# A change to a kernel

A Trainium2 kernel in Tile for eight cores. Each change is traced through the code before it is run; then its result is given, and at the end why.

## The inputs

From the reference program:

~~~python
D_MODEL = 1024
BATCH = 1
SEQ = 512
DEPTH = 2
MEM_LEN = 256
GRID_W = 64
CHUNK = 128
Q_BLOCK = 128
EPS = 1e-6
GM_GROUPS = 4
GM_GROUP_DIM = 128
GM_WIDTH = GM_GROUPS * GM_GROUP_DIM
HEAD_DIM = 64
N_Q_HEADS = 8
N_KV_HEADS = 2
Q_PER_KV = N_Q_HEADS // N_KV_HEADS
ATT_WIDTH = N_Q_HEADS * HEAD_DIM
KV_WIDTH = N_KV_HEADS * HEAD_DIM
ROPE_THETA = 10000.0
MIX_WIDTH = GM_WIDTH + ATT_WIDTH
IN_WIDTH = 2 * GM_WIDTH + ATT_WIDTH + 2 * KV_WIDTH
SPLITS = (GM_WIDTH, 2 * GM_WIDTH, 2 * GM_WIDTH + ATT_WIDTH, 2 * GM_WIDTH + ATT_WIDTH + KV_WIDTH)
X_HEADS = 4
X_HEAD_DIM = D_MODEL // X_HEADS
N_EXPERTS = 16
EC_FACTOR = 2
EXPERT_FF = 1024
kernel_name = 'hybrid_gmlp_gqa_ec_encoder'
_drawn_inputs = setup_float32
def setup_float32(seed: int = 0) -> dict:
    key = jax.random.key(0)
    ks = jax.random.split(key, 24)
    def nrm(k, shape, scale):
        return jax.random.normal(k, shape, jnp.float32) * scale
    def gain(k, shape):
        return 1.0 + 0.05 * jax.random.normal(k, shape, jnp.float32)
    L, D = DEPTH, D_MODEL
    return {
        'x': nrm(ks[0], (BATCH, SEQ, D), 1.0),
        'mem': nrm(ks[1], (BATCH, MEM_LEN, D), 1.0),
        'mix_norm_g': gain(ks[2], (L, D)),
        'w_in': nrm(ks[3], (L, D, IN_WIDTH), D ** -0.5),
        'gm_v_norm_g': gain(ks[4], (L, GM_WIDTH)),
        'gm_w_s': nrm(ks[5], (L, GM_GROUPS, CHUNK, CHUNK), CHUNK ** -0.5),
        'gm_b_s': gain(ks[6], (L, GM_GROUPS, CHUNK)),
        'q_norm_g': gain(ks[7], (L, HEAD_DIM)),
        'k_norm_g': gain(ks[8], (L, HEAD_DIM)),
        'branch_norm_g': gain(ks[9], (L, 2, GM_WIDTH)),
        'w_out': nrm(ks[10], (L, MIX_WIDTH, D), MIX_WIDTH ** -0.5),
        'xattn_norm_g': gain(ks[11], (L, D)),
        'mem_norm_g': gain(ks[12], (D,)),
        'xattn_w_q': nrm(ks[13], (L, D, D), D ** -0.5),
        'xattn_w_kv': nrm(ks[14], (L, D, 2 * D), D ** -0.5),
        'xattn_w_o': nrm(ks[15], (L, D, D), D ** -0.5),
        'ffn_norm_g': gain(ks[16], (L, D)),
        'w_router': nrm(ks[17], (L, D, N_EXPERTS), D ** -0.5),
        'w_gate': nrm(ks[18], (L, N_EXPERTS, D, EXPERT_FF), D ** -0.5),
        'w_up': nrm(ks[19], (L, N_EXPERTS, D, EXPERT_FF), D ** -0.5),
        'w_down': nrm(ks[20], (L, N_EXPERTS, EXPERT_FF, D), EXPERT_FF ** -0.5),
        'final_norm_g': gain(ks[21], (D,)),
    }
def setup_float32(seed=0):
    import zlib
    import numpy as np
    out = dict(_drawn_inputs(seed))
    spreads = {}
    factors = {'xattn_norm_g': 5.971, 'mem_norm_g': 5.861, 'ffn_norm_g': 2.703}
    for name, (base, spread) in spreads.items():
        noise = np.random.default_rng([zlib.crc32(name.encode()), seed]).standard_normal(out[name].shape)
        drawn = base * np.exp(spread * noise) if base else spread * noise
        out[name] = jnp.asarray(drawn.astype(out[name].dtype))
    for name, factor in factors.items():
        out[name] = (out[name] * factor).astype(out[name].dtype)
    return out
def setup_inputs():
    return {k: jnp.asarray(v).astype(jnp.bfloat16) for k, v in setup_float32(0).items()}
~~~

## The kernel

This version passes the check below. Parts that the changes do not touch are left out, as marked.

~~~python
import math
import numpy as np
import concourse.bass as bass
import concourse.tile as tile
from concourse import mybir
D = mybir.dt
F32, F16, BF, F32R = D.float32, D.float16, D.bfloat16, D.float32r
A = mybir.ActivationFunctionType
O = mybir.AluOpType
AX = mybir.AxisListType
G = [list(range(8))]
EPS = 1e-6
P = 128
EXP_SET = "natural_log_exp_and_others"
def input_shard_spec():
    c = ("core_a", "core_b", "hbm")
    return {
        "x": (None, c, None),
        "gm_w_s": (None, None, "hbm", None),
        "gm_b_s": (None, None, "hbm"),
        "w_gate": (None, c, None, None),
        "w_up": (None, c, None, None),
        "w_down": (None, c, None, None),
    }
def _tables():
# ... lines 26 to 30 left out
    C = np.repeat(cs, 2, axis=1).T
    S = np.repeat(sn, 2, axis=1).T.copy()
    S[0::2] *= -1
    rope = np.concatenate([np.tile(C, (2, 1)), np.tile(S, (2, 1))], 1).astype(np.float32)
# ... lines 35 to 38 left out
    i2 = np.tile(np.eye(64, dtype=np.float32), (2, 1))
    u = np.tile(np.triu(np.ones((64, 64), np.float32), 1), (2, 1))
    it = np.tile(np.arange(64, dtype=np.float32), 2)[:, None]
    cst = np.concatenate([ident, perm, blk, i2, u, it], 1).astype(np.float32)
    return rope, cst
def kernel(tc, ins, outs):
# ... lines 45 to 47 left out
    cst_d = nc.inline_tensor(cst_np, name="cst_tab")
    V, S, T, Q = nc.vector, nc.scalar, nc.tensor, nc.sync
    st = {"set": None, "pre": None, "since": []}
    def nosync(frm, to):
        tc.add_manual_dep(frm.ins, to.ins.name, mybir.DependencyInfo(mybir.DependencyClass.NoSync, mybir.DependencyReason.DATA), reason="act table order")
    def use_set(name):
        if st["set"] == name:
            return
        p = S.preload_act_table_set(name)
        for i in st["since"]:
            nosync(p, i)
        if st["pre"] is not None:
            nosync(p, st["pre"])
        st.update(set=name, pre=p, since=[])
    def act(out, in_, func, **kw):
        need = {A.Ln: EXP_SET, A.Exp: EXP_SET, A.Gelu_apprx_tanh: "gelu_apprx_tanh_and_others", A.Silu: "silu_and_others"}.get(func)
        if need:
            use_set(need)
        i = S.activation(out, in_, func, **kw)
        if need:
            nosync(i, st["pre"])
            st["since"].append(i)
        return i
    def mm(out, lhsT, rhs, start, stop, skip=False, **kw):
        return T.matmul(out, lhsT, rhs, start=start, stop=stop, skip_group_check=skip, **kw)
    with (
        tc.sbuf_pool(name="cst", bufs=1) as cp,
        tc.sbuf_pool(name="wts", bufs=1) as wp,
        tc.sbuf_pool(name="exch", bufs=1) as xp,
        tc.sbuf_pool(name="work", bufs=1) as kp,
        tc.psum_pool(name="ps", bufs=8) as pp,
    ):
        pid = nc.partition_id()
        def ps(shape, dtype=F32):
            return pp.tile(shape, dtype, tag="ps", name="ps")
        def wk(shape, dtype, tag, bufs=1):
            return kp.tile(shape, dtype, tag=tag, name=tag, bufs=bufs)
        use_set(EXP_SET)
        x_in = wk([64, 1024], BF, "vt")
        Q.dma_start(out=x_in[:], in_=ins["x"][0, :, :])
        cst = cp.tile([P, 513], F32, name="cst")
        S.dma_start(out=cst[:], in_=cst_d[:, :])
        mem_in = wk([P, 2, 1024], BF, "pt0")
        Q.dma_start(out=mem_in[:], in_=ins["mem"][0].rearrange("(c p) f -> p c f", p=128))
        rope = cp.tile([P, 2, 64], F32, name="rope")
        rope_src = rope_d[:, :].rearrange("p (a t) -> p a t", a=2)
        gls = [cp.tile([64, 128], BF, name="gl0"), cp.tile([64, 128], BF, name="gl1")]
        rows, nrow = {}, [0, 0]
        def gload(name, i, n, eng, parts):
            rows[name] = (i, nrow[i])
            for lo, hi, c0, c1, src, v in parts:
                o = gls[i][nrow[i] + lo : nrow[i] + hi, c0:c1]
                eng.dma_start(out=o if v is None else o.rearrange(v[0], **v[1]), in_=src)
            nrow[i] += n
        def rowsof(ap):
            return ap.rearrange("l (c p) -> (l c) p", p=128)
        gload("mix", 0, 16, S, [(0, 16, 0, 128, rowsof(ins["mix_norm_g"][:, :]), None)])
        gload("mem", 0, 8, S, [(0, 8, 0, 128, ins["mem_norm_g"][:].rearrange("(c p) -> c p", p=128), None)])
        for nm, key in (("qn", "q_norm_g"), ("kn", "k_norm_g")):
            src = ins[key][:, :].unsqueeze(1).broadcast_to([2, 2, 64])
            gload(nm, 0, 2, S, [(0, 2, 0, 128, src, ("l (s p) -> l s p", {"s": 2}))])
        gp = nc.gpsimd
        gp.dma_start(out=rope[:], in_=rope_src[:, :, bass.ds(pid * 64, 64)])
        gload("gv", 0, 8, gp, [(0, 8, 0, 128, rowsof(ins["gm_v_norm_g"][:, :]), None)])
        bn = ins["branch_norm_g"]
        gload("bg", 0, 8, gp, [(4 * l, 4 * l + 4, 0, 128, bn[l, 0, :].rearrange("(c p) -> c p", p=128), None) for l in range(2)])
        gload("ba", 0, 8, gp, [(4 * l, 4 * l + 4, 0, 128, bn[l, 1, :].rearrange("(s c p) -> c s p", s=2, p=64), ("c (s p) -> c s p", {"s": 2})) for l in range(2)])
        gload("xat", 1, 16, gp, [(0, 16, 0, 128, rowsof(ins["xattn_norm_g"][:, :]), None)])
        gload("ffn", 1, 16, gp, [(0, 16, 0, 128, rowsof(ins["ffn_norm_g"][:, :]), None)])
        gload("fin", 1, 8, gp, [(0, 8, 0, 128, ins["final_norm_g"][:].rearrange("(c p) -> c p", p=128), None)])
        NB = 5
        W, todo = {}, []
        def grab(src, n=1024):
            t = wp.tile([P, 8, 1024], BF, tag="w", name="w", bufs=NB)
            for k in range(8):
                Q.dma_start(out=t[:, k, 0:n], in_=src[:, k, :])
            return t
        def kp_(v):
            return v.rearrange("(k p) n -> p k n", p=128)
        def load_out(l):
            t = wp.tile([P, 8, 1024], BF, tag="w", name="w", bufs=NB)
            src = ins["w_out"][l]
            for k in range(4):
                Q.dma_start(out=t[:, k, :], in_=kp_(src)[:, k, :])
            v = src[512:1024, :].rearrange("(s c p) n -> s p c n", s=2, p=64)
            for s in range(2):
                for c in range(2):
                    Q.dma_start(out=t[s * 64 : s * 64 + 64, 4 + 2 * c : 6 + 2 * c, :], in_=v[s][:, 2 * c : 2 * c + 2, :])
            return t
        def load_kv(l):
            t = wp.tile([P, 8, 256], BF, tag="wkv", name="wkv")
            v = ins["xattn_w_kv"][l].rearrange("(k p) (s n) -> p k s n", p=128, s=2)
            for s in range(2):
                Q.dma_start(out=t[:, :, s * 128 : s * 128 + 128], in_=v[:, :, s, bass.ds(pid * 128, 128)])
            return t
        for l in range(2):
            todo += [
                (("qkv", l), lambda l=l: grab(kp_(ins["w_in"][l])[:, :, 1024:1792], n=768)),
                (("uv", l), lambda l=l: grab(kp_(ins["w_in"][l])[:, :, 0:1024])),
                (("out", l), lambda l=l: load_out(l)),
                (("q", l), lambda l=l: grab(kp_(ins["xattn_w_q"][l]))),
                (("o", l), lambda l=l: grab(kp_(ins["xattn_w_o"][l]))),
            ]
            for nm, e in (("w_gate", 0), ("w_up", 0), ("w_gate", 1), ("w_up", 1), ("w_down", 0), ("w_down", 1)):
                todo.append(((nm, e, l), lambda nm=nm, e=e, l=l: grab(kp_(ins[nm][l, e]))))
        def more(n=1):
            for _ in range(n):
                if todo:
                    key, f = todo.pop(0)
                    W[key] = f()
        more(1)
        wkv0 = load_kv(0)
        more(1)
        ws = wk([64, 8, 128], BF, "vp")
        gp.dma_start(out=ws[:], in_=ins["gm_w_s"][:, :, :, :].rearrange("l g i j -> i (l g) j"))
        bs = cp.tile([P, 8, 64], BF, name="bs")
        gp.dma_start(out=bs[:], in_=ins["gm_b_s"][:, :, :].rearrange("l g i -> (l g i)").unsqueeze(0).broadcast_to([P, 512]))
        wr = cp.tile([P, 16, 16], BF, name="wr")
        gp.dma_start(out=wr[:], in_=ins["w_router"][:, :, :].rearrange("l (k p) e -> p (l k) e", p=128))
        more(3)
        id32, blk32 = cst[:, 0:128], cst[:, 256:384]
        i2, upper, iota = cst[:, 384:448], cst[:, 448:512], cst[:, 512:513]
        def const(dtype, src, m, a, name, n=P):
            t = cp.tile([P, n], dtype, name=name)
            V.tensor_scalar(t[:], src[:, 0:n], m, a, op0=O.mult, op1=O.add)
            return t
        idbf = const(BF, id32, 1.0, 0.0, "idbf")
        o1024 = const(F32R, id32, 0.0, 1.0 / 1024, "o1024")
        b64r = const(F32R, blk32, 1.0 / 64, 0.0, "b64r")
        eps = cp.tile([P, 1], F32, name="eps")
        V.memset(eps[:], EPS)
        xT = cp.tile([P, 8, 64], F32, name="xT")
        xps = ps([P, 8, 64], BF)
        for c in range(8):
            T.transpose(xps[:, c, :], x_in[:, c * 128 : c * 128 + 128], idbf[0:64, 0:64])
        V.tensor_copy(xT[:], xps[:])
        gT = [cp.tile([P, 64], F32, name=f"gT{i}") for i in range(2)]
        def gains(i):
            n = nrow[i]
            gps = ps([P, 64], BF)
            T.transpose(gps[:, 0:n], gls[i][0:n, :], idbf[0:n, 0:n])
            V.tensor_copy(gT[i][:, 0:n], gps[:, 0:n])
        gains(0)
        def gain(name, l, n):
            i, a = rows[name]
            return gT[i][:, a + l * n : a + l * n + n]
        def consts2():
            r = {}
            r["id16"] = const(F16, id32, 1.0, 0.0, "id16")
            r["one32"] = const(F32, id32, 0.0, 1.0, "one32", n=64)
            r["blkb"] = const(BF, blk32, 1.0, 0.0, "blkb")
            r["o512"] = const(F32R, id32, 0.0, 1.0 / 512, "o512")
            r["negb"] = const(BF, id32, 0.0, -1.0, "negb")
            r["one16"] = const(F16, id32, 0.0, 1.0, "one16")
            wps = ps([P, 8, 64], BF)
            for i in range(8):
                T.transpose(wps[:, i, :], ws[:, i, :], idbf[0:64, 0:64])
            r["wst"] = cp.tile([P, 8, 64], BF, name="wst")
            V.tensor_copy(r["wst"][:], wps[:])
            return r
        km = [[xp.tile([P, 8, 256], F16, name=f"km{l}{i}") for i in range(2 - l)] for l in range(2)]
        vm = [xp.tile([P, 8, 2, 128], F16, name=f"vm{l}") for l in range(2)]
        ac = [xp.tile([P, 8], F32, name=f"ac{l}") for l in range(2)]
        def exchange(stream, *parts):
            outs_ = [p[0] for p in parts]
            with tc.collective(replica_groups=G, shared_outs=outs_, sems=len(parts), stream=stream) as cc:
                incs = [cc.remote_dma_broadcast_einops(dst, src, remote_sem=s_, **kw) for s_, (dst, src, kw) in zip(cc.sems, parts)]
                for s_, inc, dst in zip(cc.sems, incs, outs_):
                    cc.wait_inc(s_, inc, acquire=[dst])
        def rstd_of(pst, n, tag):
            ln = wk([P, n], F32, tag + "ln")
            act(ln[:], pst, A.Ln, bias=eps[:])
            rs = wk([P, n], F32, tag)
            act(rs[:], ln[:], A.Exp, scale=-0.5)
            return rs
        def col_stats(src, nch, ones):
            sq = wk([P, nch, 64], F32R, "sq", bufs=2)
            S.activation(sq[:], src, A.Square)
            pst = ps([P, 64])
            for c in range(nch):
                mm(pst[:], ones[:], sq[:, c, :], c == 0, c == nch - 1)
            return pst
        def bc(ap, n):
            return ap.unsqueeze(1).broadcast_to([ap.shape[0], n, ap.shape[-1]])
        def gb(g, n=64):
            return g.unsqueeze(2).broadcast_to([g.shape[0], g.shape[1], n])
        def scaled(src, g, nch, ns, tag):
            if ns == 1:
                h = wk([P, nch, 64], F16, tag + "h")
                for a in range(0, nch, 4):
                    V.tensor_tensor(h[:, a : a + 4, :], src[:, a : a + 4, :], gb(g[:, a : a + 4]), op=O.mult)
                return [h]
            xg = wk([P, nch, 64], F32, "xg")
            hi = wk([P, nch, 64], F16, tag + "h")
            lo = wk([P, nch, 64], F16, tag + "l")
            for a in range(0, nch, 4):
                z = slice(a, a + 4)
                V.tensor_tensor(xg[:, z, :], src[:, z, :], gb(g[:, z]), op=O.mult)
                V.tensor_copy(hi[:, z, :], xg[:, z, :])
            for a in range(0, nch, 4):
                z = slice(a, a + 4)
                V.tensor_tensor(lo[:, z, :], xg[:, z, :], hi[:, z, :], op=O.subtract)
            return [hi, lo]
        def split2(src, shape, tag):
            hi, lo = wk(shape, F16, tag), wk(shape, F16, tag + "l")
            V.tensor_copy(hi[:], src)
            V.tensor_tensor(lo[:], src, hi[:], op=O.subtract)
            return [hi, lo]
        def proj(out, lhs, hs, nk=8):
            n = nk * len(hs)
            i = 0
            for h in hs:
                for k in range(nk):
                    mm(out, lhs(k), h[:, k, :], i == 0, i == n - 1)
                    i += 1
        def proj_bank(out, nm, lhs, hs, ks, off=0):
            n = len(hs) * nm * len(ks)
            i = 0
            for h in hs:
                for m in range(nm):
                    for k in ks:
                        mm(out[:, m, :], lhs(m, k), h[:, k - off, :], i == 0, i == n - 1, True)
                        i += 1
        def memory_norm():
            mh = xp.tile([P, 2, 8, 256], F16, tag="x3", name="mh")
            g = gain("mem", 0, 8)
            pst = ps([P, 256])
            for b in range(2):
                pt = ps([P, 4, 2, 128], BF)
                for f in range(4):
                    for c in range(2):
                        fc = b * 4 + f
                        T.transpose(pt[:, f, c, :], mem_in[:, c, fc * 128 : fc * 128 + 128], idbf[:])
                ptv = pt[:].rearrange("p f c n -> p f (c n)")
                sq = wk([P, 4, 256], F32R, "pt1")
                S.activation(sq[:], ptv, A.Square)
                for f in range(4):
                    fc = b * 4 + f
                    mm(pst[:], o1024[:], sq[:, f, :], fc == 0, fc == 7)
                    S.activation(mh[:, 0, fc, :], ptv[:, f, :], A.Copy, scale=g[:, fc : fc + 1])
                    V.scalar_tensor_tensor(mh[:, 1, fc, :], ptv[:, f, :], g[:, fc : fc + 1], mh[:, 0, fc, :], op0=O.mult, op1=O.subtract)
            mrs = rstd_of(pst[:], 256, "mrs")
            pT = ps([P, 2, 128])
            for c in range(2):
                T.transpose(pT[:, c, :], mrs[:, c * 128 : c * 128 + 128], id32)
            mcol = wk([P, 2], F32, "mcol")
            V.tensor_copy(mcol[:], pT[:, :, 0])
            return mh, mrs, mcol
        def memory_kv(l, wkv, mem):
            mh, mrs, mcol = mem
            nh = 2 if l == 0 else 1
            pk = ps([P, 256])
            n = 8 * nh
            for i in range(n):
                mm(pk[:], wkv[:, i % 8, 0:128], mh[:, i // 8, i % 8, :], i == 0, i == n - 1)
            pv = ps([P, 2, 128])
            for c in range(2):
                for i in range(n):
                    mm(pv[:, c, :], mh[:, i // 8, i % 8, c * 128 : c * 128 + 128], wkv[:, i % 8, 128:256], i == 0, i == n - 1)
            if l == 0:
                k32 = wk([P, 256], F32, "rz")
                V.tensor_tensor(k32[:], pk[:], mrs[:], op=O.mult)
                ks = split2(k32[:], [P, 256], "ks")
            else:
                ks = [wk([P, 256], F16, "ks")]
                V.tensor_tensor(ks[0][:], pk[:], mrs[:], op=O.mult)
            vs = wk([P, 2, 128], F16, "vs")
            for c in range(2):
                S.activation(vs[:, c, :], pv[:, c, :], A.Copy, scale=mcol[:, c : c + 1])
            exchange("mem", *[(km[l][i][:], ks[i][:], {"repeat": "R p f -> S p R f"}) for i in range(2 - l)], (vm[l][:], vs[:], {"repeat": "R p c f -> S p R c f"}))
        def layer(l, mid):
            ns = 2 if l == 0 else 1
            AT = F32 if l == 0 else F16
# ... lines 321 to 353 left out
            vva = xp.tile([P, 512], AT, tag="vva", name="vva")
            kva = [xp.tile([P, 512], F16, tag=f"kva{i}", name="kva") for i in range(ns)]
# ... lines 356 to 377 left out
            pgv = ps([P, 4, 64])
            proj_bank(pgv, 4, lambda m, k: wB[:, k, 512 + m * 128 : 640 + m * 128], hs, range(8))
            pgu = ps([P, 4, 64])
            proj_bank(pgu, 4, lambda m, k: wB[:, k, m * 128 : m * 128 + 128], hs, range(8))
            gv = wk([P, 4, 64], F32, "gv")
            V.tensor_tensor(gv[:], pgv[:], bc(rs[:], 4), op=O.mult)
            gu = wk([P, 4, 64], F32, "gu")
            V.tensor_tensor(gu[:], pgu[:], bc(rs[:], 4), op=O.mult)
            act(gv[:], gv[:], A.Gelu_apprx_tanh)
            act(gu[:], gu[:], A.Gelu_apprx_tanh)
            if l == 0:
                C.update(consts2())
                gains(1)
            pgs = col_stats(gv[:], 4, C["o512"])
            rv = rstd_of(pgs[:], 64, "rsv")
            vn = wk([P, 4, 64], AT, "vn")
            V.tensor_tensor(vn[:], gv[:], bc(rv[:], 4), op=O.mult)
            va = xp.tile([P, 8, 256], AT, tag="x1", name="va")
            exchange("va", (va[:], vn[:].rearrange("p g t -> p (g t)"), {"repeat": "R p f -> S p R f"}))
            more(2)
            mid(0)
            ka = kva
            idA = id32 if l == 0 else C["id16"][:]
            pvt = ps([P, 4, 128], AT)
            for j in range(4):
                T.transpose(pvt[:, j, :], vva[:, j * 128 : j * 128 + 128], idA)
            vt = wk([P, 4, 128], AT, "vt")
            V.tensor_copy(vt[:], pvt[:])
            mx = wk([P, 4], BF, "mx")
            dg = wk([P, 4, 128], BF, "dg")
            pt = [wk([P, 4, 256], AT, f"pt{kv}") for kv in range(2)]
            for i in range(2):
                for kv in range(2):
                    h0 = kv * 64
                    sp = ps([P, 512])
# ... lines 413 to 416 left out
            for jp in range(2):
                for kv in range(2):
                    h0 = kv * 64
                    sT = ps([P, 2, 256])
                    for jj in range(2):
                        j = jp * 2 + jj
                        for n, (ki, qi) in enumerate(((0, 0), (0, 1), (1, 0))[: 2 * ns - 1]):
                            mm(sT[:, jj, :], ka[ki][h0 : h0 + 64, j * 128 : j * 128 + 128], qf[qi][h0 : h0 + 64, :, :], jj == 0 and n == 0, False, True)
                    for jj in range(2):
                        for i in range(2):
                            mm(sT[:, jj, i * 128 : i * 128 + 128], C["negb"][:], dg[:, kv * 2 + i, :], False, jj == 1 and i == 1, True)
                    act(pt[kv][:, jp * 2 : jp * 2 + 2, :], sT[:], A.Exp, scale=0.125)
            vp = wk([P, 4, 2, 64], AT, "vp")
            V.tensor_copy(vp[:].rearrange("p g r t -> p r g t"), va[:, bass.ds((pid // 2) * 2, 2), :].rearrange("p r (g t) -> p r g t", g=4))
            pv2 = ps([P, 4, 128], AT)
            for g in range(4):
                T.transpose(pv2[:, g, :], vp[:, g, :, :], idA)
            vs = [wk([P, 4, 128], F16, f"vtk{i}") for i in range(ns)]
            V.tensor_copy(vs[0][:], pv2[:])
            if ns == 2:
                V.tensor_tensor(vs[1][:], pv2[:], vs[0][:], op=O.subtract)
            pmx = ps([P, 4, 64])
            for g in range(4):
                for i, v in enumerate(vs):
                    mm(pmx[:, g, :], v[:, g, :], C["wst"][:, l * 4 + g, :], i == 0, i == ns - 1)
            gm = wk([P, 4, 64], F32, "gm")
            V.tensor_tensor(gm[:], pmx[:], gb(gain("gv", l, 4)), op=O.mult)
            V.tensor_tensor(gm[:], gm[:], bs[:, l * 4 : l * 4 + 4, :], op=O.add)
            V.tensor_tensor(gm[:], gm[:], gu[:], op=O.mult)
            def branch(src, g, k0, tag):
                pb = col_stats(src[:], 4, C["o512"])
                hb = scaled(src, g, 4, ns, "mg" + tag)
                rb = rstd_of(pb[:], 64, "rb" + tag)
                pw = ps([P, 8, 64])
                proj_bank(pw, 8, lambda m, k: W["out", l][:, k, m * 128 : m * 128 + 128], hb, range(k0, k0 + 4), off=k0)
                u = wk([P, 8, 64], F32, "xg")
                V.tensor_tensor(u[:], pw[:], bc(rb[:], 8), op=O.mult)
                V.tensor_tensor(xT[:], xT[:], u[:], op=O.add)
            branch(gm, gain("bg", l, 4), 0, "g")
            po = ps([P, 256])
            pz = ps([P, 256])
            on = C["one32"][:] if l == 0 else C["one16"][:, 0:64]
            for dst, lw in ((pz, lambda j, h: on), (po, lambda j, h: vt[:, j, h : h + 64])):
                for j in range(4):
                    for kv in range(2):
                        h0 = kv * 64
                        mm(dst[h0 : h0 + 64, :], lw(j, h0), pt[kv][:, j, :], j == 0, j == 3)
            rz = wk([P, 256], F32, "rz")
            act(rz[:], pz[:], A.Ln)
            act(rz[:], rz[:], A.Exp, scale=-1.0)
            at = wk([P, 4, 64], F32, "at")
            V.tensor_tensor(at[:].rearrange("p c t -> p (c t)"), po[:], rz[:], op=O.mult)
            branch(at, gain("ba", l, 4), 4, "a")
            more()
            pst = col_stats(xT[:], 8, o1024)
            hs = scaled(xT, gain("xat", l, 8), 8, ns, "h")
            rs = rstd_of(pst[:], 64, "rsx")
            pq2 = ps([P, 8, 64])
            proj_bank(pq2, 8, lambda m, k: W["q", l][:, k, m * 128 : m * 128 + 128], hs, range(8))
            more()
            if ns == 1:
                q2 = [wk([P, 8, 64], F16, "q2")]
                V.tensor_tensor(q2[0][:], pq2[:], bc(rs[:], 8), op=O.mult)
            else:
                q32 = wk([P, 8, 64], F32, "xg")
# ... lines 482 to 527 left out
            def token_stats():
                sqd = wk([P, 8, 128], F32R, "pt1")
                S.activation(sqd[:, :, 0:64], xT[:], A.Square)
                gp.tensor_tensor(sqd[:, :, 64:128], xT[:], xT[:], op=O.mult)
                pcol = ps([P, 2])
                for k in range(8):
                    mm(pcol[:], sqd[:, k, :], o1024[:, 0:2], k == 0, k == 7)
                return rstd_of(pcol[:, 0:1], 1, "rst")
            def token_major(h, dtype, rcol, idt, tag):
                pht = ps([64, 1024], dtype)
                for c in range(8):
                    T.transpose(pht[:, c * 128 : c * 128 + 128], h[:, c, :], idt)
                ht = wk([64, 1024], dtype, tag)
                V.tensor_scalar(ht[:, 0:512], pht[:, 0:512], rcol[0:64, :], None, op0=O.mult)
                S.activation(ht[:, 512:1024], pht[:, 512:1024], A.Copy, scale=rcol[0:64, :])
                return ht
# ... lines 544 to 551 left out
            nmx = wk([P, 1], F32, "nmx")
            V.tensor_reduce(nmx[:], plg[:], axis=AX.X, op=O.max, negate=True)
            V.tensor_tensor(nmx[:], nmx[:], rcol[:], op=O.mult)
            ex = wk([P, 16], F32, "ex")
            sm = wk([P, 1], F32, "sm")
            act(ex[:], plg[:], A.Exp, scale=rcol[:], bias=nmx[:], accum_out=sm[:])
            V.reciprocal(sm[:], sm[:])
            af = wk([P, 8], F32, f"af{l}")
            ev = ex[:].rearrange("p (s e) -> p e s", e=2)
            for o in range(2):
                V.tensor_scalar(af[o * 64 : o * 64 + 64, :], ev[o * 64 : o * 64 + 64, o, :], sm[o * 64 : o * 64 + 64, :], None, op0=O.mult)
            exchange("ac", (ac[l][:], af[:], {"rearrange": "R p S -> S p R"}))
            ht = token_major(hs[0], F16, rcol, C["id16"][:], "vp")
            ha = xp.tile([P, 4, 1024], F16, tag="x2", name="ha")
            exchange("ha", (ha[:], ht[:], {"repeat": "R (j p) f -> S (R p) j f", "sizes": {"j": 4, "p": 16}}))
            acl = ac[l]
            da = wk([P, 8, 64], F32, "qg")
            V.tensor_tensor(da[:], bc(i2, 8), gb(acl[:]), op=O.mult)
            par = ps([P, 512])
            mm(par[:], blk32, da[:].rearrange("p r t -> p (r t)"), True, True)
            ar = wk([P, 512], F32, "qt1")
            S.copy(ar[:], par[:])
            prk = ps([P, 512])
            for R in range(8):
                gt = wk([P, 512], BF, "gt", bufs=4)
                c1 = 64 * R + 64
                V.tensor_scalar(gt[:, 0:c1], ar[:, 0:c1], acl[:, R : R + 1], None, op0=O.is_lt)
                if R < 7:
                    V.tensor_scalar(gt[:, c1:512], ar[:, c1:512], acl[:, R : R + 1], None, op0=O.is_le)
                eq = wk([P, 64], BF, "eq", bufs=4)
                V.scalar_tensor_tensor(eq[:], ar[:, c1 - 64 : c1], acl[:, R : R + 1], upper, op0=O.is_equal, op1=O.mult)
                mm(prk[:], C["blkb"][:], gt[:], R == 0, False, True)
                mm(prk[:, c1 - 64 : c1], C["blkb"][:], eq[:], False, R == 7, True)
            dt_ = wk([P, 512], F16, "gu")
            V.tensor_scalar(dt_[:].rearrange("p (j r q) -> p r j q", j=4, r=8), prk[:].rearrange("p (r j q) -> p r j q", j=4, r=8), iota, None, op0=O.is_equal)
            pdd = ps([P, 4, 128], F16)
            for j in range(4):
                T.transpose(pdd[:, j, :], dt_[:, j * 128 : j * 128 + 128], C["id16"][:])
            dd = wk([P, 4, 128], F16, "gv")
            V.tensor_copy(dd[:], pdd[:])
            xs = wk([P, 8, 128], F16, "vt")
            for hf in range(2):
                pxs = ps([P, 4, 128])
                for c in range(4):
                    dc = hf * 4 + c
                    for j in range(4):
                        mm(pxs[:, c, :], ha[:, j, dc * 128 : dc * 128 + 128], dd[:, j, :], j == 0, j == 3)
                (V.tensor_copy if hf == 0 else S.copy)(xs[:, hf * 4 : hf * 4 + 4, :], pxs[:])
            gsc = wk([P, 512], F32, "qt2")
            gate = wk([P, 1], F32, "gate")
            V.scalar_tensor_tensor(gsc[:], prk[:], iota, ar[:], op0=O.is_equal, op1=O.mult, accum_out=gate[:])
            z = wk([P, 8, 128], F16, "pt1")
            for e in range(2):
                pa_, pu_ = ps([P, 8, 64]), ps([P, 8, 64])
                for dst, w in ((pa_, W["w_gate", e, l]), (pu_, W["w_up", e, l])):
                    proj_bank(dst, 8, lambda m, k: w[:, k, m * 128 : m * 128 + 128], [xs[:, :, e * 64 : e * 64 + 64]], range(8))
                more(2)
                sl = wk([P, 8, 64], F32, "sl")
                act(sl[:], pa_[:], A.Silu)
                V.tensor_tensor(z[:, :, e * 64 : e * 64 + 64], sl[:], pu_[:], op=O.mult)
            y = wk([P, 1024], F16, "pt0")
            pa = xp.tile([P, 2, 8, 256], F16, tag="x1", name="pa")
            pt_ = xp.tile([P, 2, 8, 4, 64], F16, tag="x3", name="pt_")
            for n in range(2):
                py = ps([P, 512])
                for k in range(8):
                    for e in range(2):
                        mm(py[e * 64 : e * 64 + 64, :], z[:, k, e * 64 : e * 64 + 64], W["w_down", e, l][:, k, n * 512 : n * 512 + 512], k == 0, k == 7)
                V.tensor_scalar(y[:, n * 512 : n * 512 + 256], py[:, 0:256], gate[:], None, op0=O.mult)
                S.activation(y[:, n * 512 + 256 : n * 512 + 512], py[:, 256:512], A.Copy, scale=gate[:])
                for c4 in range(4):
# ... lines 623 to 625 left out
                    (V.tensor_copy if c % 2 == 0 else S.copy)(pt_[:, n, :, c4, :], pc[:].rearrange("p (s t) -> p s t", s=8))
            more(2)
            exchange("pa", *[(pa[:, n], pt_[:, n].rearrange("p s c t -> p (s c t)"), {"rearrange": "R p (S f) -> S p R f"}) for n in range(2)])
            psum = ps([P, 512])
            for n in range(2):
                for R in range(8):
                    mm(psum[:, n * 256 : n * 256 + 256], C["id16"][:], pa[:, n, R, :], R == 0, R == 7)
                V.tensor_tensor(xT[:, 4 * n : 4 * n + 4, :], xT[:, 4 * n : 4 * n + 4, :], psum[:, n * 256 : n * 256 + 256].rearrange("p (c t) -> p c t", c=4), op=O.add)
        C, TS, M = {}, {}, {}
        def mid0(i):
            if i == 0:
                M["m"] = memory_norm()
                memory_kv(0, wkv0, M["m"])
                M["w"] = load_kv(1)
                memory_kv(1, M["w"], M["m"])
        layer(0, mid0)
        layer(1, lambda i: None)
        yo = wk([P, 8, 64], F32, "xg")
        V.tensor_tensor(yo[:], xT[:], gb(gain("fin", 0, 8)), op=O.mult)
        rcol = TS["stats"]()
        pht = [ps([64, 512]) for _ in range(2)]
        ysb = wk([64, 1024], BF, "vp")
        oa = wp.tile([64, 2, 8, 512], BF, tag="w", name="w", bufs=NB)
        for n in range(2):
# ... lines 650 to 658 left out
~~~

## The check

Each version is built for the chip and then run in the instruction-level simulator with its race detector on. The run must end, and the outputs must be finite and agree with the reference within bounds. A version can fail by a data race, a semaphore race, a deadlock, NaN or inf, wrong values, a read of memory that it has not written, or a refusal by the build. The simulator fills memory that was never written with NaN and refuses most reads of bytes that still belong to an earlier tile. Tile gives a tile its slot at its first write; tiles of one tag take their slots in the order in which the code first writes them, while other ready work may be reordered; a deadlock over slots is found when the kernel is built.

## Change 1, to the kernel above

~~~diff
--- before.py
+++ after.py
@@ -5,6 +5,7 @@
 from concourse import mybir
 D = mybir.dt
 F32, F16, BF, F32R = D.float32, D.float16, D.bfloat16, D.float32r
+I32 = D.int32
 A = mybir.ActivationFunctionType
 O = mybir.AluOpType
 AX = mybir.AxisListType
@@ -86,13 +87,10 @@
         x_in = wk([64, 1024], BF, "vt")
         Q.dma_start(out=x_in[:], in_=ins["x"][0, :, :])
         cst = cp.tile([P, 513], F32, name="cst")
-        S.dma_start(out=cst[:], in_=cst_d[:, :])
-        mem_in = wk([P, 2, 1024], BF, "pt0")
-        Q.dma_start(out=mem_in[:], in_=ins["mem"][0].rearrange("(c p) f -> p c f", p=128))
         rope = cp.tile([P, 2, 64], F32, name="rope")
         rope_src = rope_d[:, :].rearrange("p (a t) -> p a t", a=2)
-        gls = [cp.tile([64, 128], BF, name="gl0"), cp.tile([64, 128], BF, name="gl1")]
-        rows, nrow = {}, [0, 0]
+        gls = [cp.tile([64, 128], BF, name=f"gl{i}") for i in range(3)]
+        rows, nrow = {}, [0, 0, 0]
         def gload(name, i, n, eng, parts):
             rows[name] = (i, nrow[i])
             for lo, hi, c0, c1, src, v in parts:
@@ -102,25 +100,33 @@
         def rowsof(ap):
             return ap.rearrange("l (c p) -> (l c) p", p=128)
         gload("mix", 0, 16, S, [(0, 16, 0, 128, rowsof(ins["mix_norm_g"][:, :]), None)])
-        gload("mem", 0, 8, S, [(0, 8, 0, 128, ins["mem_norm_g"][:].rearrange("(c p) -> c p", p=128), None)])
+        S.dma_start(out=cst[:], in_=cst_d[:, :])
         for nm, key in (("qn", "q_norm_g"), ("kn", "k_norm_g")):
             src = ins[key][:, :].unsqueeze(1).broadcast_to([2, 2, 64])
-            gload(nm, 0, 2, S, [(0, 2, 0, 128, src, ("l (s p) -> l s p", {"s": 2}))])
+            gload(nm, 1, 2, S, [(0, 2, 0, 128, src, ("l (s p) -> l s p", {"s": 2}))])
         gp = nc.gpsimd
         gp.dma_start(out=rope[:], in_=rope_src[:, :, bass.ds(pid * 64, 64)])
-        gload("gv", 0, 8, gp, [(0, 8, 0, 128, rowsof(ins["gm_v_norm_g"][:, :]), None)])
+        gload("mem", 1, 8, gp, [(0, 8, 0, 128, ins["mem_norm_g"][:].rearrange("(c p) -> c p", p=128), None)])
+        gload("gv", 1, 8, gp, [(0, 8, 0, 128, rowsof(ins["gm_v_norm_g"][:, :]), None)])
         bn = ins["branch_norm_g"]
-        gload("bg", 0, 8, gp, [(4 * l, 4 * l + 4, 0, 128, bn[l, 0, :].rearrange("(c p) -> c p", p=128), None) for l in range(2)])
-        gload("ba", 0, 8, gp, [(4 * l, 4 * l + 4, 0, 128, bn[l, 1, :].rearrange("(s c p) -> c s p", s=2, p=64), ("c (s p) -> c s p", {"s": 2})) for l in range(2)])
-        gload("xat", 1, 16, gp, [(0, 16, 0, 128, rowsof(ins["xattn_norm_g"][:, :]), None)])
-        gload("ffn", 1, 16, gp, [(0, 16, 0, 128, rowsof(ins["ffn_norm_g"][:, :]), None)])
-        gload("fin", 1, 8, gp, [(0, 8, 0, 128, ins["final_norm_g"][:].rearrange("(c p) -> c p", p=128), None)])
+        gload("bg", 1, 8, gp, [(4 * l, 4 * l + 4, 0, 128, bn[l, 0, :].rearrange("(c p) -> c p", p=128), None) for l in range(2)])
+        gload("ba", 1, 8, gp, [(4 * l, 4 * l + 4, 0, 128, bn[l, 1, :].rearrange("(s c p) -> c s p", s=2, p=64), ("c (s p) -> c s p", {"s": 2})) for l in range(2)])
+        gload("xat", 2, 16, gp, [(0, 16, 0, 128, rowsof(ins["xattn_norm_g"][:, :]), None)])
+        gload("ffn", 2, 16, gp, [(0, 16, 0, 128, rowsof(ins["ffn_norm_g"][:, :]), None)])
+        gload("fin", 2, 8, gp, [(0, 8, 0, 128, ins["final_norm_g"][:].rearrange("(c p) -> c p", p=128), None)])
         NB = 5
+        DEPTH = 4
+        sent = []
+        def wload(out, in_):
+            i = Q.dma_start(out=out, in_=in_)
+            if len(sent) >= DEPTH:
+                tc.add_manual_dep(i.ins, sent[-DEPTH].ins.name, mybir.DependencyInfo(mybir.DependencyClass.Sync, mybir.DependencyReason.DATA), reason="bound the weight queue")
+            sent.append(i)
         W, todo = {}, []
         def grab(src, n=1024):
             t = wp.tile([P, 8, 1024], BF, tag="w", name="w", bufs=NB)
             for k in range(8):
-                Q.dma_start(out=t[:, k, 0:n], in_=src[:, k, :])
+                wload(t[:, k, 0:n], src[:, k, :])
             return t
         def kp_(v):
             return v.rearrange("(k p) n -> p k n", p=128)
@@ -128,17 +134,17 @@
             t = wp.tile([P, 8, 1024], BF, tag="w", name="w", bufs=NB)
             src = ins["w_out"][l]
             for k in range(4):
-                Q.dma_start(out=t[:, k, :], in_=kp_(src)[:, k, :])
+                wload(t[:, k, :], kp_(src)[:, k, :])
             v = src[512:1024, :].rearrange("(s c p) n -> s p c n", s=2, p=64)
             for s in range(2):
                 for c in range(2):
-                    Q.dma_start(out=t[s * 64 : s * 64 + 64, 4 + 2 * c : 6 + 2 * c, :], in_=v[s][:, 2 * c : 2 * c + 2, :])
+                    wload(t[s * 64 : s * 64 + 64, 4 + 2 * c : 6 + 2 * c, :], v[s][:, 2 * c : 2 * c + 2, :])
             return t
         def load_kv(l):
-            t = wp.tile([P, 8, 256], BF, tag="wkv", name="wkv")
+            t = wp.tile([P, 8, 256], BF, tag="wkv", name="wkv", bufs=2)
             v = ins["xattn_w_kv"][l].rearrange("(k p) (s n) -> p k s n", p=128, s=2)
             for s in range(2):
-                Q.dma_start(out=t[:, :, s * 128 : s * 128 + 128], in_=v[:, :, s, bass.ds(pid * 128, 128)])
+                wload(t[:, :, s * 128 : s * 128 + 128], v[:, :, s, bass.ds(pid * 128, 128)])
             return t
         for l in range(2):
             todo += [
@@ -155,16 +161,19 @@
                 if todo:
                     key, f = todo.pop(0)
                     W[key] = f()
+        more(2)
+        mem_in = xp.tile([P, 2, 1024], BF, tag="x2", name="mem_in")
+        wload(mem_in[:], ins["mem"][0].rearrange("(c p) f -> p c f", p=128))
+        wkvs = [load_kv(0)]
         more(1)
-        wkv0 = load_kv(0)
-        more(1)
+        wkvs.append(load_kv(1))
         ws = wk([64, 8, 128], BF, "vp")
         gp.dma_start(out=ws[:], in_=ins["gm_w_s"][:, :, :, :].rearrange("l g i j -> i (l g) j"))
         bs = cp.tile([P, 8, 64], BF, name="bs")
         gp.dma_start(out=bs[:], in_=ins["gm_b_s"][:, :, :].rearrange("l g i -> (l g i)").unsqueeze(0).broadcast_to([P, 512]))
         wr = cp.tile([P, 16, 16], BF, name="wr")
         gp.dma_start(out=wr[:], in_=ins["w_router"][:, :, :].rearrange("l (k p) e -> p (l k) e", p=128))
-        more(3)
+        more(2)
         id32, blk32 = cst[:, 0:128], cst[:, 256:384]
         i2, upper, iota = cst[:, 384:448], cst[:, 448:512], cst[:, 512:513]
         def const(dtype, src, m, a, name, n=P):
@@ -181,13 +190,14 @@
         for c in range(8):
             T.transpose(xps[:, c, :], x_in[:, c * 128 : c * 128 + 128], idbf[0:64, 0:64])
         V.tensor_copy(xT[:], xps[:])
-        gT = [cp.tile([P, 64], F32, name=f"gT{i}") for i in range(2)]
+        gT = [cp.tile([P, 64], F32, name=f"gT{i}") for i in range(3)]
         def gains(i):
             n = nrow[i]
             gps = ps([P, 64], BF)
             T.transpose(gps[:, 0:n], gls[i][0:n, :], idbf[0:n, 0:n])
             V.tensor_copy(gT[i][:, 0:n], gps[:, 0:n])
         gains(0)
+        gains(1)
         def gain(name, l, n):
             i, a = rows[name]
             return gT[i][:, a + l * n : a + l * n + n]
@@ -196,6 +206,12 @@
             r["id16"] = const(F16, id32, 1.0, 0.0, "id16")
             r["one32"] = const(F32, id32, 0.0, 1.0, "one32", n=64)
             r["blkb"] = const(BF, blk32, 1.0, 0.0, "blkb")
+            r["halfb"] = const(BF, blk32, 0.5, 0.0, "halfb")
+            r["upi"] = cp.tile([P, 64], I32, name="upi")
+            V.tensor_copy(r["upi"][:], upper)
+            r["ccon"] = cp.tile([P, 512], BF, name="ccon")
+            for c in range(8):
+                V.memset(r["ccon"][:, c * 64 : c * 64 + 64], c * 0.5)
             r["o512"] = const(F32R, id32, 0.0, 1.0 / 512, "o512")
             r["negb"] = const(BF, id32, 0.0, -1.0, "negb")
             r["one16"] = const(F16, id32, 0.0, 1.0, "one16")
@@ -279,11 +295,11 @@
                         fc = b * 4 + f
                         T.transpose(pt[:, f, c, :], mem_in[:, c, fc * 128 : fc * 128 + 128], idbf[:])
                 ptv = pt[:].rearrange("p f c n -> p f (c n)")
-                sq = wk([P, 4, 256], F32R, "pt1")
-                S.activation(sq[:], ptv, A.Square)
                 for f in range(4):
                     fc = b * 4 + f
-                    mm(pst[:], o1024[:], sq[:, f, :], fc == 0, fc == 7)
+                    sq = wk([P, 256], F32R, "gs", bufs=2)
+                    S.activation(sq[:], ptv[:, f, :], A.Square)
+                    mm(pst[:], o1024[:], sq[:], fc == 0, fc == 7)
                     S.activation(mh[:, 0, fc, :], ptv[:, f, :], A.Copy, scale=g[:, fc : fc + 1])
                     V.scalar_tensor_tensor(mh[:, 1, fc, :], ptv[:, f, :], g[:, fc : fc + 1], mh[:, 0, fc, :], op0=O.mult, op1=O.subtract)
             mrs = rstd_of(pst[:], 256, "mrs")
@@ -387,7 +403,7 @@
             act(gu[:], gu[:], A.Gelu_apprx_tanh)
             if l == 0:
                 C.update(consts2())
-                gains(1)
+                gains(2)
             pgs = col_stats(gv[:], 4, C["o512"])
             rv = rstd_of(pgs[:], 64, "rsv")
             vn = wk([P, 4, 64], AT, "vn")
@@ -395,7 +411,6 @@
             va = xp.tile([P, 8, 256], AT, tag="x1", name="va")
             exchange("va", (va[:], vn[:].rearrange("p g t -> p (g t)"), {"repeat": "R p f -> S p R f"}))
             more(2)
-            mid(0)
             ka = kva
             idA = id32 if l == 0 else C["id16"][:]
             pvt = ps([P, 4, 128], AT)
@@ -426,6 +441,29 @@
                         for i in range(2):
                             mm(sT[:, jj, i * 128 : i * 128 + 128], C["negb"][:], dg[:, kv * 2 + i, :], False, jj == 1 and i == 1, True)
                     act(pt[kv][:, jp * 2 : jp * 2 + 2, :], sT[:], A.Exp, scale=0.125)
+            po = ps([P, 256])
+            pz = ps([P, 256])
+            on = C["one32"][:] if l == 0 else C["one16"][:, 0:64]
+            for dst, lw in ((pz, lambda j, h: on), (po, lambda j, h: vt[:, j, h : h + 64])):
+                for j in range(4):
+                    for kv in range(2):
+                        h0 = kv * 64
+                        mm(dst[h0 : h0 + 64, :], lw(j, h0), pt[kv][:, j, :], j == 0, j == 3)
+            rz = wk([P, 256], F32, "rz")
+            act(rz[:], pz[:], A.Ln)
+            act(rz[:], rz[:], A.Exp, scale=-1.0)
+            at = wk([P, 4, 64], F32, "at")
+            V.tensor_tensor(at[:].rearrange("p c t -> p (c t)"), po[:], rz[:], op=O.mult)
+            def branch(src, g, k0, tag):
+                pb = col_stats(src[:], 4, C["o512"])
+                hb = scaled(src, g, 4, ns, "mg" + tag)
+                rb = rstd_of(pb[:], 64, "rb" + tag)
+                pw = ps([P, 8, 64])
+                proj_bank(pw, 8, lambda m, k: W["out", l][:, k, m * 128 : m * 128 + 128], hb, range(k0, k0 + 4), off=k0)
+                u = wk([P, 8, 64], F32, "xg")
+                V.tensor_tensor(u[:], pw[:], bc(rb[:], 8), op=O.mult)
+                V.tensor_tensor(xT[:], xT[:], u[:], op=O.add)
+            mid(0)
             vp = wk([P, 4, 2, 64], AT, "vp")
             V.tensor_copy(vp[:].rearrange("p g r t -> p r g t"), va[:, bass.ds((pid // 2) * 2, 2), :].rearrange("p r (g t) -> p r g t", g=4))
             pv2 = ps([P, 4, 128], AT)
@@ -443,29 +481,7 @@
             V.tensor_tensor(gm[:], pmx[:], gb(gain("gv", l, 4)), op=O.mult)
             V.tensor_tensor(gm[:], gm[:], bs[:, l * 4 : l * 4 + 4, :], op=O.add)
             V.tensor_tensor(gm[:], gm[:], gu[:], op=O.mult)
-            def branch(src, g, k0, tag):
-                pb = col_stats(src[:], 4, C["o512"])
-                hb = scaled(src, g, 4, ns, "mg" + tag)
-                rb = rstd_of(pb[:], 64, "rb" + tag)
-                pw = ps([P, 8, 64])
-                proj_bank(pw, 8, lambda m, k: W["out", l][:, k, m * 128 : m * 128 + 128], hb, range(k0, k0 + 4), off=k0)
-                u = wk([P, 8, 64], F32, "xg")
-                V.tensor_tensor(u[:], pw[:], bc(rb[:], 8), op=O.mult)
-                V.tensor_tensor(xT[:], xT[:], u[:], op=O.add)
             branch(gm, gain("bg", l, 4), 0, "g")
-            po = ps([P, 256])
-            pz = ps([P, 256])
-            on = C["one32"][:] if l == 0 else C["one16"][:, 0:64]
-            for dst, lw in ((pz, lambda j, h: on), (po, lambda j, h: vt[:, j, h : h + 64])):
-                for j in range(4):
-                    for kv in range(2):
-                        h0 = kv * 64
-                        mm(dst[h0 : h0 + 64, :], lw(j, h0), pt[kv][:, j, :], j == 0, j == 3)
-            rz = wk([P, 256], F32, "rz")
-            act(rz[:], pz[:], A.Ln)
-            act(rz[:], rz[:], A.Exp, scale=-1.0)
-            at = wk([P, 4, 64], F32, "at")
-            V.tensor_tensor(at[:].rearrange("p c t -> p (c t)"), po[:], rz[:], op=O.mult)
             branch(at, gain("ba", l, 4), 4, "a")
             more()
             pst = col_stats(xT[:], 8, o1024)
@@ -560,6 +576,7 @@
             ev = ex[:].rearrange("p (s e) -> p e s", e=2)
             for o in range(2):
                 V.tensor_scalar(af[o * 64 : o * 64 + 64, :], ev[o * 64 : o * 64 + 64, o, :], sm[o * 64 : o * 64 + 64, :], None, op0=O.mult)
+            V.tensor_scalar(af[:].bitcast(I32), af[:].bitcast(I32), -2, None, op0=O.bitwise_and)
             exchange("ac", (ac[l][:], af[:], {"rearrange": "R p S -> S p R"}))
             ht = token_major(hs[0], F16, rcol, C["id16"][:], "vp")
             ha = xp.tile([P, 4, 1024], F16, tag="x2", name="ha")
@@ -571,17 +588,25 @@
             mm(par[:], blk32, da[:].rearrange("p r t -> p (r t)"), True, True)
             ar = wk([P, 512], F32, "qt1")
             S.copy(ar[:], par[:])
+            up = wk([P, 8], F32, "up")
+            V.tensor_scalar(up[:].bitcast(I32), acl[:].bitcast(I32), 1, None, op0=O.bitwise_or)
+            thr = wk([P, 8, 64], F32, "qt2")
+            V.tensor_tensor(thr[:].bitcast(I32), gb(acl[:]).bitcast(I32), bc(C["upi"][:], 8), op=O.bitwise_or)
             prk = ps([P, 512])
-            for R in range(8):
-                gt = wk([P, 512], BF, "gt", bufs=4)
+            mm(prk[:], C["blkb"][:], C["ccon"][:], True, False, True)
+            gd = wk([P, 512], BF, "gd")
+            V.tensor_tensor(gd[:], ar[:], thr[:].rearrange("p r t -> p (r t)"), op=O.is_lt)
+            mm(prk[:], C["blkb"][:], gd[:], False, False, True)
+            for n in range(7):
+                R = 7 - n
+                gt = wk([P, 512], BF, "gt", bufs=2)
+                V.tensor_scalar(gt[:, 0 : 64 * R], ar[:, 0 : 64 * R], acl[:, R : R + 1], None, op0=O.is_lt)
+                mm(prk[:, 0 : 64 * R], C["blkb"][:], gt[:, 0 : 64 * R], False, False, True)
+                R = n
+                gu_ = wk([P, 512], BF, "gs", bufs=2)
                 c1 = 64 * R + 64
-                V.tensor_scalar(gt[:, 0:c1], ar[:, 0:c1], acl[:, R : R + 1], None, op0=O.is_lt)
-                if R < 7:
-                    V.tensor_scalar(gt[:, c1:512], ar[:, c1:512], acl[:, R : R + 1], None, op0=O.is_le)
-                eq = wk([P, 64], BF, "eq", bufs=4)
-                V.scalar_tensor_tensor(eq[:], ar[:, c1 - 64 : c1], acl[:, R : R + 1], upper, op0=O.is_equal, op1=O.mult)
-                mm(prk[:], C["blkb"][:], gt[:], R == 0, False, True)
-                mm(prk[:, c1 - 64 : c1], C["blkb"][:], eq[:], False, R == 7, True)
+                S.activation(gu_[:, c1:512], ar[:, c1:512], A.Sign, scale=-1.0, bias=up[:, R : R + 1])
+                mm(prk[:, c1:512], C["halfb"][:], gu_[:, c1:512], False, n == 6, True)
             dt_ = wk([P, 512], F16, "gu")
             V.tensor_scalar(dt_[:].rearrange("p (j r q) -> p r j q", j=4, r=8), prk[:].rearrange("p (r j q) -> p r j q", j=4, r=8), iota, None, op0=O.is_equal)
             pdd = ps([P, 4, 128], F16)
@@ -597,7 +622,7 @@
                     for j in range(4):
                         mm(pxs[:, c, :], ha[:, j, dc * 128 : dc * 128 + 128], dd[:, j, :], j == 0, j == 3)
                 (V.tensor_copy if hf == 0 else S.copy)(xs[:, hf * 4 : hf * 4 + 4, :], pxs[:])
-            gsc = wk([P, 512], F32, "qt2")
+            gsc = wk([P, 512], BF, "gd")
             gate = wk([P, 1], F32, "gate")
             V.scalar_tensor_tensor(gsc[:], prk[:], iota, ar[:], op0=O.is_equal, op1=O.mult, accum_out=gate[:])
             z = wk([P, 8, 128], F16, "pt1")
@@ -606,7 +631,7 @@
                 for dst, w in ((pa_, W["w_gate", e, l]), (pu_, W["w_up", e, l])):
                     proj_bank(dst, 8, lambda m, k: w[:, k, m * 128 : m * 128 + 128], [xs[:, :, e * 64 : e * 64 + 64]], range(8))
                 more(2)
-                sl = wk([P, 8, 64], F32, "sl")
+                sl = wk([P, 8, 64], F32, "qg")
                 act(sl[:], pa_[:], A.Silu)
                 V.tensor_tensor(z[:, :, e * 64 : e * 64 + 64], sl[:], pu_[:], op=O.mult)
             y = wk([P, 1024], F16, "pt0")
@@ -635,9 +660,9 @@
         def mid0(i):
             if i == 0:
                 M["m"] = memory_norm()
-                memory_kv(0, wkv0, M["m"])
-                M["w"] = load_kv(1)
-                memory_kv(1, M["w"], M["m"])
+                memory_kv(0, wkvs[0], M["m"])
+            if i == 1:
+                memory_kv(1, wkvs[1], M["m"])
         layer(0, mid0)
         layer(1, lambda i: None)
         yo = wk([P, 8, 64], F32, "xg")
~~~

### Trace

1. Hunks in the diff's order.
- `I32` is added.
- `cst` loads after "mix"; `mem_in` leaves tag "pt0"; `gls` has three tiles, and "mem", "qn", "kn", "gv", "bg", "ba" go to index 1.
- `wload` ties each weight DMA to the fourth before it; "wkv" gets two slots.
- `mem_in` takes tag "x2"; both `load_kv` calls come early.
- `gT` has three tiles; `gains(1)` moves early and `gains(2)` late.
- `halfb`, `upi`, `ccon` are new.
- The memory square is one 256-column piece in tag "gs".
- `mid(0)` moves behind attention; `po`, `pz`, `rz`, `at`, `branch` move ahead of it.
- `af` loses its low bit; ranking uses `up`, `thr`, `gd`, `gt`, `gs`.
- `gsc` takes "gd", `sl` takes "qg".
- `mid0` splits on i == 0 and i == 1.

2. Gain rows. Index 0 holds 16 rows. Index 1 counts qn 0–1, kn 2–3, mem 4–11, gv 12–19, bg 20–27, ba 28–35: 36 rows. Index 2 holds 16 + 16 + 8 = 40. All fit 64. `gains(1)` transposes `gls[1][0:36, :]`, all written by the gloads. `gain` looks up `rows[name]`, so each name follows its new tile. First use of index 2 is `gain("xat", l, 8)`, after `gains(2)`. Closed.

3. Does the depth bound make a cycle? The call is `tc.add_manual_dep(i.ins, sent[-DEPTH].ins.name, ...)`. `nosync(i, st["pre"])` orders an activation behind its preload with the same argument order, so the first argument is the later instruction. DMA 4 waits for DMA 0, DMA 5 for DMA 1, and so on; every edge points back in program order. The class is Sync, so the wait is for completion, which the Trainium skill's DMA page requires where one DMA must follow another. No cycle arises.

4. Weight slots. Tag "w": `more(2)`, `more(1)`, `more(2)` give five tiles for NB = 5 (qkv, uv, out, q, o), as before. `more(2)` after the "va" exchange asks for the sixth and seventh, which need qkv and uv; their readers stand earlier in the code. "wkv" has two slots for two tiles, so `load_kv(1)` waits for no reader. An order over slots is kept.

5. Tags touched by moving `mid(0)`. `pt[0]` and `pt[1]` are now first written before `mid(0)` is traced, but `mem_in` is in "x2" and the square in "gs". "rz" is written for attention, read by `at`, then written as `k32`; all attention readers stand before. "x2" next serves `ha`, at the router; all `mem_in` readers are in `memory_norm`. Peers write `ha` remotely into that slot: `tc.collective(... shared_outs=outs_ ...)` names the tile, and Tile's collective has ready signals its peers wait for. "x3" holds `mh` until `pt_`.

6. PSUM in the moved part. `pz` is written first, then `po`; each is [P, 256] fp32, 1 KiB in its own bank. Rows h0 = 0 and 64 are separate quadrants, so each `start` at j = 0 clears only its own half's bits. In `memory_norm`, live at once are `pst`, one or two `pt` banks, and `po`, `pz` until read: below eight. `pst` accumulates from fc == 0 to fc == 7 with the transposes in other banks. The "gs" square alternates two 1 KiB slots and each is read by the next `mm`. That is sound.

7. Does the new rank equal the old? `af` is AND-ed with -2, so every score has low bit 0. `up` is score | 1, the next float above.
- Constant: `ccon` in block c is 0.5c; `blkb` sums 64 rows, giving 32c.
- Diagonal: `thr` has the extra bit where `upper` is 1 (p < t), so `ar < thr` means less, or equal with an earlier token. This is the old is_lt plus eq times upper.
- Lower: n = 0, R = 7 covers columns 0:448; n = 3, R = 4, 0:256; n = 6, R = 1, 0:64. Strict, as before.
- Upper: n = 0, R = 0 covers 64:512; n = 3, 256:512; n = 6, 448:512. Sign(up - ar) is +1 for ar <= acl and -1 otherwise, never 0. With `halfb` it sums to count - 32. Column block c gets blocks R = 0..c-1, so -32c cancels the constant.
The ranks agree, and all terms are exact in bf16.

8. PSUM of `prk`. `mm(prk[:], C["blkb"][:], C["ccon"][:], True, ...)` covers all 512 columns and clears the bits first; the later partial writes only add. Matmuls start and complete in program order, as the skill's TensorE page states. Only written columns of `gt` and `gu_` are read. Closed by the slices `gt[:, 0 : 64 * R]` and `gu_[:, c1:512]`.

9. Are the bit operations legal? They run on VectorE with int32 views of SBUF tiles. The skill's DVE operand page says AND and OR pass raw bits and an immediate is a raw 32-bit pattern. `upi` is a converting copy of 0 and 1, so it holds integers. How the builder encodes `-2` is unseen; an int32 view suggests the integer pattern. `ar` is a matmul of one nonzero score times 1.0; the earlier `is_equal` already needed that copy exact.

10. Sign is called through `S.activation`, outside `use_set`. Is it in the loaded exp set? The skill's ScalarE page lists cheap functions as filler in every set and Sign among the 1-ULP ones, but does not name Sign as filler. It also says a back-end pass normally puts a load before an activation needing one. Square and Copy are called this way too. A residual risk remains.

11. Reused scratch. `thr` in "qt2" is 2 KiB and read by `gd`; `gsc` in "gd" is written after the `gd` matmul. `gate` stays fp32, and one nonzero term per row makes its sum. `sl` in "qg" follows `da`, long consumed. Space grows by about 4 KiB for "wkv" plus little else; no total is formed.

12. Who writes `km[1]` and `vm[1]`? `memory_kv(1, wkvs[1], M["m"])` runs only on `mid(1)`. No printed line calls `mid(1)`; lines 482–527 are left out. The parameter `i` and the old test `if i == 0` indicate calls with other values. If so, `mh` lives still, provided the call precedes `pt_`. The printed lines do not show a failure.

13. Weighing: no printed line gives a fault. The riskiest new access is the remote write of `ha` into the slot of `mem_in`, closed by `shared_outs=outs_` together with all `mem_in` reads standing earlier. Open points are the unseen `mid(1)`, the Sign table and the immediate -2. A pass is forecast.

Verdict before the run: it passes the check (chance of passing: 77 in 100).

### Result

The version passed the check.

## Why change 1 passed

A near version deadlocked:

~~~text
concourse.bass_interp.DeadlockException: Deadlock detected!
Tile pt0_701 (needed by I-730, InstActivation from kernel.py::67) is waiting for a slot of tag 'pt0' (without tag= or offset=, a tile's tag is its name) of pool 'work' (bufs=1); all of that tag's slots are held by pt0_156.
Tile w_1109 (needed by I-1110, InstDMACopy from kernel.py::121) is waiting for a slot of tag 'w' (without tag= or offset=, a tile's tag is its name) of pool 'wts' (bufs=5); all of that tag's slots are held by w_161, w_179, w_188, w_674, w_683.
If the tiles on a line above must be live at the same time, raise bufs= for their tag or give some of them another tag.
[cut]
~~~

From that version to this one:

~~~diff
--- before.py
+++ after.py
@@ -163,5 +163,5 @@
                     W[key] = f()
         more(2)
-        mem_in = wk([P, 2, 1024], BF, "pt0")
+        mem_in = xp.tile([P, 2, 1024], BF, tag="x2", name="mem_in")
         wload(mem_in[:], ins["mem"][0].rearrange("(c p) f -> p c f", p=128))
         wkvs = [load_kv(0)]
@@ -296,9 +296,9 @@
                         T.transpose(pt[:, f, c, :], mem_in[:, c, fc * 128 : fc * 128 + 128], idbf[:])
                 ptv = pt[:].rearrange("p f c n -> p f (c n)")
-                sq = wk([P, 4, 256], F32R, "pt1")
-                S.activation(sq[:], ptv, A.Square)
                 for f in range(4):
                     fc = b * 4 + f
-                    mm(pst[:], o1024[:], sq[:, f, :], fc == 0, fc == 7)
+                    sq = wk([P, 256], F32R, "gs", bufs=2)
+                    S.activation(sq[:], ptv[:, f, :], A.Square)
+                    mm(pst[:], o1024[:], sq[:], fc == 0, fc == 7)
                     S.activation(mh[:, 0, fc, :], ptv[:, f, :], A.Copy, scale=g[:, fc : fc + 1])
                     V.scalar_tensor_tensor(mh[:, 1, fc, :], ptv[:, f, :], g[:, fc : fc + 1], mh[:, 0, fc, :], op0=O.mult, op1=O.subtract)
~~~

It could most easily have broken where `mid(0)` moved behind the attention code. `pt[0]` has tag "pt0", which has one slot. Tile gives a slot at first write and keeps each tag's order.

In the near version `mem_in` also had tag "pt0". The message says pt0_701, needed by an InstActivation, waits while pt0_156 holds the slot. The numbers fit a count of tiles and instructions in code order. From pt0_156, one DMA, a "wkv" tile and its two DMAs lead to w_161, so it is `mem_in`. From w_683, eight DMAs, `pvt`, four transposes, `vt`, its copy, `mx` and `dg` lead to pt0_701, so it is `pt[0]`, first written by `act(pt[kv]..., A.Exp, scale=0.125)`.

`mem_in` is freed only after the transposes in `memory_norm`. Those need "ps" tiles that come in that tag's order after `po` and `pz`, whose matmuls read `pt`: a cycle. The near `sq` in "pt1" queued behind `pt[1]`, which attention frees, so that wait closes no cycle by itself.

The second line is likely a consequence: w_1109 waits for a "w" slot that `W["out", 0]` frees only in `branch`, beyond the cycle.

This version writes `tag="x2", name="mem_in"` and squares into "gs". The printed later tenants, `ha` and `gu_`, are first written after `memory_norm`. The left-out lines are not seen. The original kernel had `mem_in` in "pt0" too, but called `mid(0)` before attention.

The deciding rule is the slot rule in the task's check together with the message. A build deadlock leaves no program for a chip.

The trace in hindsight. Step 5 decided it: "`mem_in` is in "x2" and the square in "gs"". It states why the moved `mid(0)` takes no slot that attention's `pt` needs, though it does not follow the "ps" order that would have closed the cycle.

"The ranks agree" in step 7 holds for the scores after the AND with -2: two scores that differ only in the low bit now tie and go by token order.

Step 13 ranked the remote write of `ha` as the riskiest access; the near run points to the slot order instead. Step 12 rested on left-out lines for `mid(1)`, step 9 on a guess about `-2`, step 10 on the Sign table. The pass settles the first two for the simulator; the chip is not run.

To carry over. When a block moves behind other code, list each tile that is written before the block and read inside it, and check that no tile of its one-slot tag is first written between, with the PSUM tag's order counted too.
